# A change to a kernel

A Trainium2 kernel in raw Bass. Each change is traced through the code before it is run; then its result is given, and at the end why.

## The inputs

From the reference program:

~~~python
D_MODEL = 1024
BATCH = 1
SEQ = 512
DEPTH = 1
N_META = 16
ATT_HEADS = 4
ATT_HEAD_DIM = 64
ATT_V_DIM = 2 * ATT_HEAD_DIM
REC_HEADS = 4
REC_DK = 128
REC_DV = 128
ATT_WIDTH = ATT_HEADS * ATT_V_DIM
REC_WIDTH = REC_HEADS * REC_DV
MIX_WIDTH = ATT_WIDTH + REC_WIDTH
COL_SIZES = (
    ATT_HEADS * 2 * ATT_HEAD_DIM,
    ATT_HEADS * 2 * ATT_HEAD_DIM,
    ATT_WIDTH,
    REC_HEADS * REC_DK,
    REC_HEADS * REC_DK,
    REC_WIDTH,
    REC_WIDTH,
)
IN_COLS = sum(COL_SIZES)
SPLIT_POINTS = tuple(int(v) for v in np.cumsum(COL_SIZES)[:-1])
Q_BLOCK = 128
REC_CHUNK = 64
ROPE_THETA = 10000.0
PEER_HEADS = 8
PEER_QUERY_DIM = 256
N_KEYS = 128
N_EXPERTS = N_KEYS * N_KEYS
PEER_TOPK = 16
PEER_BLOCK = 128
EPS = 1e-6
EXPAND = 2
D_MIX = EXPAND * D_MODEL
D_SSD = D_MIX // 2
D_MLA = D_MIX - D_SSD
SSD_HEAD_DIM = 64
SSD_HEADS = D_SSD // SSD_HEAD_DIM
SSD_GROUPS = 2
SSD_HPG = SSD_HEADS // SSD_GROUPS
SSD_STATE = 128
CONV_WIDTH = 4
CHUNK = 128
MLA_HEADS = 8
D_FF = 2816
def setup_inputs(seed=0):
    out = dict(first_inputs(seed))
    for name, value in second_inputs(seed + 1).items():
        if name != "x":
            out[name + "_2"] = value
    return out
def setup_inputs(seed=0):
    import zlib
    import numpy as np
    out = dict(_drawn_inputs(seed))
    spreads = {}
    factors = {'rec_norm_w': 3.631,
     'diff_lambda_k2': 6.195,
     'diff_subln_w': 2.832,
     'final_norm_w': 2.75,
     'norm_ffn1_2': 2.745,
     'conv_b_2': 7.426,
     'd_skip_2': 28.158,
     'ssd_norm_w_2': 9.423,
     'q_norm_w_2': 8.0,
     'kv_norm_w_2': 3.312,
     'mla_norm_w_2': 9.015,
     'norm_ffn2_2': 3.38}
    for name, (base, spread) in spreads.items():
        noise = np.random.default_rng([zlib.crc32(name.encode()), seed]).standard_normal(out[name].shape)
        drawn = base * np.exp(spread * noise) if base else spread * noise
        out[name] = __import__('jax').numpy.asarray(drawn.astype(out[name].dtype))
    for name, factor in factors.items():
        out[name] = (out[name] * factor).astype(out[name].dtype)
    return out
~~~

## The kernel

This version passes the check below. Parts that the changes do not touch are left out, as marked.

~~~python
import math
from contextlib import ExitStack
import concourse.bass as bass
import numpy as np
from concourse import mybir
F32 = mybir.dt.float32
F32R = mybir.dt.float32r
U32 = mybir.dt.uint32
I32 = mybir.dt.int32
ALU = mybir.AluOpType
ACT = mybir.ActivationFunctionType
AX = mybir.AxisListType
P = 128
D = 1024
KC = D // P
T = 512
TT = T // P
NM = 16
NT = NM + T
HALF = NT // 2
BANK = 512
# ... lines 22 to 24 left out
AH, AHD, AV = 4, 64, 128
# ... lines 26 to 28 left out
PH, TOPK, NK = 8, 16, 128
# ... lines 30 to 34 left out
MH, NOPE, ROPE, MV = 8, 64, 32, 128
QKD = NOPE + ROPE
# ... lines 37 to 39 left out
        self.engine, self.semaphore, self.count, self.base = engine, semaphore, start, 0
    def link(self, instruction):
        self.count += 1
        instruction.then_inc(self.semaphore, 1)
        self.engine.wait_ge(self.semaphore, self.base + self.count)
class Core:
    def __init__(self, nc, ctx):
        self.nc, self.ctx, self.steps, self.sems = nc, ctx, {}, {}
    def sem(self, name):
        if name not in self.sems:
            self.sems[name] = [self.nc.alloc_semaphore(name=numbered(name)), 0]
        return self.sems[name][0]
# ... lines 52 to 55 left out
    def chain(self, engine, name):
        if name not in self.steps:
            self.steps[name] = Chain(engine, self.sem(name), 0)
        self.steps[name].engine = engine
        return self.steps[name]
class Signal:
    def __init__(self, core, name):
        self.core, self.name, self.handle = core, name, core.sem(name)
# ... lines 64 to 67 left out
        self.core.sems[self.name][1] = self.base + n
# ... lines 69 to 72 left out
def sbuf(nc, ctx, name, shape, dtype=F32):
    return ctx.enter_context(nc.sbuf_tensor(numbered(name), shape, dtype))
def psum(nc, ctx, name, shape):
    return ctx.enter_context(nc.psum_tensor(numbered(name), shape, F32))
# ... lines 77 to 84 left out
def norm_to_features(core, x, ident, feat, scale, bias=None, meta=None, rstd_out=None):
# ... lines 86 to 88 left out
    with ExitStack() as ctx:
# ... lines 90 to 92 left out
        diag = sbuf(nc, ctx, "norm_diag", [P, TT + 1, P])
# ... lines 94 to 99 left out
        tiles = [(x[:, t, :], P) for t in range(TT)]
# ... lines 101 to 105 left out
        def _(act):
            act.wait_ge(ss_clear.handle, ss_clear.at(1))
            for n, t in enumerate(range(SUMS_ACT)):
                if n:
                    act.wait_ge(sq_done.handle, sq_done.at(n))
                src, rows = tiles[t]
# ... lines 112 to 115 left out
            for f in range(KC):
                act.wait_ge(whole.handle, whole.at(f + 1))
                act.activation(feat.high[:, f, first:first + T], full[:, f % 4, :], ACT.Copy).then_inc(high.handle, 1)
        @block.vector
        def _(dve):
# ... lines 121 to 123 left out
            for n, t in enumerate(range(SUMS_ACT, n_tiles)):
                if n:
                    dve.wait_ge(sq_dve.handle, sq_dve.at(n))
                src, rows = tiles[t]
                dve.tensor_tensor_reduce(out=sq[0:rows, 1, :], in0=src, in1=src, scale=1.0, scalar=0.0, op0=ALU.mult,
                                         op1=ALU.add, accum_out=ss[0:rows, t:t + 1]).then_inc(sq_dve.handle, 1)
# ... lines 130 to 132 left out
            dve.reciprocal(rstd[:, 0:n_tiles], rstd[:, 0:n_tiles]).then_inc(ms_ready.handle, 1)
# ... lines 134 to 164 left out
        def _(pe):
            pe.wait_ge(diag_ready.handle, diag_ready.at(1))
            for f in range(KC):
                if f == 7:
                    pe.wait_ge(whole.handle, whole.at(1))
                for t in range(TT):
                    last = pe.matmul(banks[f % 7][:, t * P:(t + 1) * P], x[:, t, f * P:(f + 1) * P], diag[:, t, :],
                                     start=True, stop=True)
                last.then_inc(turned.handle, 1)
            if meta is not None:
                for f in range(KC):
                    last = pe.matmul(mbank[:, f * NM:(f + 1) * NM], meta[:, f * P:(f + 1) * P], diag[0:NM, TT, 0:NM],
# ... lines 177 to 181 left out
def load_first(core, t, dram):
    nc = core.nc
    with ExitStack() as ctx:
        loaded = core.sem("loaded")
# ... lines 186 to 190 left out
        dots, exps = core.sem("small_dots"), core.sem("small_exps")
        block = ctx.enter_context(nc.Block())
        n_loads = 12
        c_in = core.sem("c_in")
        @block.sync
        def _(sp):
            sp.dma_start(t.c_col[:, :], dram["c_2"]).then_inc(c_in, 16)
            sp.dma_start(t.meta[:, :], dram["meta_tokens"]).then_inc(loaded, 16)
            sp.dma_start(t.x[:, :, :], dram["x"].rearrange("o (t p) d -> p (o t) d", p=P)).then_inc(loaded, 16)
            sp.dma_start(t.ident[:, :], dram["ident"]).then_inc(loaded, 16)
# ... lines 201 to 203 left out
            for n, name in enumerate(("diff_lambda_q1", "diff_lambda_k1", "diff_lambda_q2", "diff_lambda_k2")):
                sp.dma_start(lam_in[:, n, :], dram[name].broadcast_to([P, AHD])).then_inc(loaded, 16)
            sp.dma_start(t.mixed_scale[:, 0:AH], dram["diff_subln_w"]).then_inc(loaded, 16)
            sp.dma_start(t.mixed_scale[:, AH:AH + RH], dram["rec_norm_w"]).then_inc(loaded, 16)
        @block.vector
        def _(dve):
            chain = core.chain(dve, "dve_step")
            dve.wait_ge(loaded, 16 * n_loads)
            for n in range(2):
                last = dve.tensor_tensor_reduce(out=lam_junk[:, n, :], in0=lam_in[:, 2 * n, :], in1=lam_in[:, 2 * n + 1, :],
                                                scale=1.0, scalar=0.0, op0=ALU.mult, op1=ALU.add,
                                                accum_out=lam_e[:, n:n + 1])
# ... lines 216 to 219 left out
            chain.link(dve.tensor_scalar(t.mixed_scale[:, 0:AH], t.mixed_scale[:, 0:AH], 1.0 - LAM0, None, ALU.mult))
            dve.wait_ge(exps, 2)
            chain.link(dve.tensor_tensor(t.neg_lam[:, :], lam_e[:, 1:2], lam_e[:, 0:1], ALU.subtract))
            chain.link(dve.tensor_scalar(t.neg_lam[:, :], t.neg_lam[:, :], -LAM0, None, ALU.add))
            chain.link(dve.tensor_tensor(lb_top[:, :], lb_in[:, 0, :], lb_in[:, 1, :], ALU.add))
            chain.link(dve.reciprocal(lb_top[:, :], lb_top[:, :]))
# ... lines 226 to 228 left out
        def _(act):
            act.wait_ge(c_in, 16)
            act.activation(t.c_col[:, :], t.c_col[:, :], ACT.Silu)
            act.wait_ge(dots, 1)
            act.activation(lam_e[:, :], lam_e[:, :], ACT.Exp).then_inc(exps, 1)
            act.activation(lb_in[:, :, :], lb_in[:, :, :], ACT.Exp).then_inc(exps, 1)
# ... lines 235 to 240 left out
def token_slabs(source, ranges, first, width=BANK):
    return [Slab(source[:, k:k + 2, :], True, ranges, list(range(first, first + len(ranges))), k, width)
            for k in range(0, KC, 2)]
def project(core, feat, slabs, moves, beside=None, beside_dve=None, before_moves=None, beside_act=None):
    nc = core.nc
    RAW, RING, BANKS = 3, 2, 8
    N = len(slabs)
    with ExitStack() as ctx:
        w_raw = sbuf(nc, ctx, "proj_raw", [P, RAW, D])
        w = Parts(core, ctx, "proj_w", [P, RING, D])
        banks = [psum(nc, ctx, f"proj_bank{i}", [P, BANK]) for i in range(BANKS)]
# ... lines 252 to 260 left out
        def _(sp):
            for n, slab in enumerate(slabs):
# ... lines 263 to 267 left out
        def _(pe):
            for n, slab in enumerate(slabs):
# ... lines 270 to 291 left out
        def _(act):
            def weights_high(n):
# ... lines 294 to 297 left out
                act.activation(w.high[:, n % RING, 0:taken(slab)], w_raw[:, n % RAW, 0:taken(slab)], ACT.Copy)\
# ... lines 299 to 302 left out
            for n, slab in enumerate(slabs):
                act.wait_ge(used.handle, used.at(n + 1))
                if n + 2 < N:
# ... lines 306 to 308 left out
                for e in (slab.outs if not slab.wide or slab.k0 == KC - 2 else []):
# ... lines 310 to 312 left out
                    for i, (dst, rows, cols) in enumerate(moves[e]):
                        last = act.activation(dst, banks[e % BANKS][rows, cols], ACT.Copy)
                    last.then_inc(moved.handle, 1)
                if beside_act is not None:
                    beside_act(act, n)
            out_done.total = closed
        @block.vector
        def _(dve):
            for n, slab in enumerate(slabs):
                dve.wait_ge(high.handle, high.at(n + 1))
                dve.tensor_tensor(w.low[:, n % RING, 0:taken(slab)], w_raw[:, n % RAW, 0:taken(slab)],
                                  w.high[:, n % RING, 0:taken(slab)].bitcast(F32), ALU.subtract).then_inc(low.handle, 1)
                if beside_dve is not None:
                    beside_dve(dve, n, moved)
        if beside is not None:
            beside(block)
        for i, ring in enumerate(w_in):
            ring.used(16 * len(range(i, N, RAW)))
# ... lines 331 to 338 stand in the diff
    for b in range(FBL):
        slabs.append(feature_slab(dram["w_in_f"], b, halves, len(moves)))
        moves += [[(t.fm[:, b, at:at + n], slice(0, P), slice(0, n))] for at, n in halves]
    for c in range(3):
        ranges = tiles + ([(0, P)] if c < 2 else [])
        slabs += token_slabs(dram["w_in_t"][c], ranges, len(moves))
        moves += [[(t.tm[:, c, tile, :], slice(0, P), slice(0, BANK))] for tile in range(TT)]
# ... lines 346 to 353 stand in the diff
        def beside(block):
            @block.gpsimd
            def _(pool):
                pool.memset(t.ada_acc[:, :], 0.0).then_inc(acc_clear, 1)
# ... lines 358 to 378 stand in the diff
    nc = core.nc
    with ExitStack() as ctx:
        turn = sbuf(nc, ctx, "turn", [P, P])
        cos = sbuf(nc, ctx, "cos", [P, NT])
        sin = sbuf(nc, ctx, "sin", [P, NT])
        swung = sbuf(nc, ctx, "swung", [P, 2, NT])
        bank = [psum(nc, ctx, f"rot_bank{i}", [P, 2, BANK]) for i in range(2)]
        tables, turned, swung_done = [core.sem(f"rope_{n}") for n in ("tables", "turned", "swung")]
        block = ctx.enter_context(nc.Block())
        @block.sync
        def _(sp):
            sp.dma_start(turn[:, :], dram["rope_turn"]).then_inc(tables, 16)
            sp.dma_start(cos[:, :], dram["rope_cos"]).then_inc(tables, 16)
            sp.dma_start(sin[:, :], dram["rope_sin"]).then_inc(tables, 16)
        @block.tensor
        def _(pe):
            pe.wait_ge(tables, 48)
            for b in range(2 * AH):
                if b >= 2:
                    pe.wait_ge(swung_done, b - 1)
                for half in range(2):
                    last = pe.matmul(bank[b % 2][:, half, 0:HALF], turn[:, :], t.fm[:, b, half * HALF:(half + 1) * HALF],
                                     start=True, stop=True)
                last.then_inc(turned, 1)
        @block.vector
        def _(dve):
            chain = core.chain(dve, "dve_step")
            for b in range(2 * AH):
                dve.wait_ge(turned, b + 1)
                dve.tensor_tensor(swung[:, b % 2, :].rearrange("p (a n) -> p a n", a=2), bank[b % 2][:, :, 0:HALF],
                                  sin[:, :].rearrange("p (a n) -> p a n", a=2), ALU.mult).then_inc(swung_done, 1)
                chain.link(dve.tensor_tensor(t.fm[:, b, :], t.fm[:, b, :], cos[:, :], ALU.mult))
                dve.wait_ge(swung_done, b + 1)
                chain.link(dve.tensor_tensor(t.fm[:, b, :], t.fm[:, b, :], swung[:, b % 2, :], ALU.add))
def first_attention(core, t, dram):
# ... lines 414 to 434 stand in the diff
        @block.tensor
# ... lines 436 to 455 stand in the diff
            def sums(u):
                h, i = units[u]
                pe.wait_ge(turned_moved, 2 * u + 2)
                if u >= 2:
                    pe.wait_ge(out_moved, u - 1)
                v = slice(h * AV, (h + 1) * AV)
                pe.matmul(out_bank[u % 2][:, :], w_meta[:, u % 2, :], t.tm_meta[:, 0, v], start=True, stop=False)
                for j in range(i + 1):
                    last = pe.matmul(out_bank[u % 2][:, :], w_turned[:, u % 2, j, :], t.tm[:, 0, j, v],
# ... lines 465 to 537 stand in the diff
    GATES = ((2, 0.5), (5, 1.0), (8, 0.5))
    Q, K = 2 * AH, 2 * AH + RH
    HALVES = [64, 32, 16, 8, 4, 2, 1]
    LV = len(HALVES)
    XR, BR = 3, 3
    W = RH * RK
    with ExitStack() as ctx:
        cum = sbuf(nc, ctx, "cum", [P, RH, NT])
        keep = sbuf(nc, ctx, "keep", [P, NT])
        row_i = sbuf(nc, ctx, "row_i", [P, P], I32)
        col_i = sbuf(nc, ctx, "col_i", [P, P], I32)
        apart_i = sbuf(nc, ctx, "apart_i", [P, P], I32)
        apart = sbuf(nc, ctx, "apart", [P, P])
        inside = sbuf(nc, ctx, "inside", [P, LV + 1, P])
        qe = sbuf(nc, ctx, "qe", [P, RH, NT])
# ... lines 553 to 555 left out
        pairs = t.fm[:, 0:TT, 0:W].rearrange("p n (h s) -> p n h s", s=P)
        keys = sbuf(nc, ctx, "keys_t", [P, 2, W])
        state = t.fm[:, TT:2 * TT, 0:W].rearrange("p m (h v) -> p m h v", v=RK)
        ones = sbuf(nc, ctx, "ones", [P, P])
        norm_w = sbuf(nc, ctx, "norm_w", [P, 3, KC])
        cols = psum(nc, ctx, "mod_cols", [P, 3, 2, KC])
        gate_bank = [psum(nc, ctx, f"mod_gate{i}", [P, BANK]) for i in range(2)]
        k_bank = psum(nc, ctx, "k_bank", [P, W])
        s_bank = psum(nc, ctx, "s_bank", [P, W])
        l_bank = [psum(nc, ctx, f"l_bank{i}", [P, RH, P]) for i in range(BR)]
        norms_in, ones_ready, cols_done, gates_done, gates_moved = [
            core.sem(f"mod_{n}") for n in ("norms_in", "ones", "cols", "gates", "gates_moved")]
        counted, apart_ready, told_apart, masks, sigmoids, gated, logs, cum_done, decays, exps, keys_ready = [
            core.sem(f"gla_{n}") for n in ("counted", "apart_ready", "told_apart", "masks", "sigmoids", "gated", "logs",
                                           "cum", "decays", "exps", "keys_ready")]
        diffs, halves_exp, xl_ready, l_done, l_moved = [
            core.sem(f"gla_{n}") for n in ("diffs", "halves_exp", "xl_ready", "l_done", "l_moved")]
        k_turned, k_moved, s_summed, s_ready, o_summed, o_moved = [
            core.sem(f"scan_{n}") for n in ("k_turned", "k_moved", "s_summed", "s_ready", "o_summed", "o_moved")]
        block = ctx.enter_context(nc.Block())
        q, k = t.fm[:, Q:Q + RH, :], t.fm[:, K:K + RH, :]
        def span(m):
            return slice(0, NM) if m == 0 else slice(NM + (m - 1) * P, NM + m * P)
        def size(m):
            return NM if m == 0 else P
# ... lines 581 to 584 left out
        def real(ap):
            return ap[:, :, NM:NT]
# ... lines 587 to 597 left out
        def _(act):
# ... lines 599 to 603 left out
            act.activation(qe[:, :, :], cum[:, :, :], ACT.Exp).then_inc(exps, 1)
            act.activation(e_last[:, :, :], cum[:, :, NM + P - 1:NM + 3 * P:P], ACT.Exp).then_inc(exps, 1)
            act.wait_ge(decays, 1)
            act.activation(kd[:, :, :], kd[:, :, :], ACT.Exp).then_inc(exps, 1)
            def halves(lv):
                act.wait_ge(diffs, lv + 1)
                act.activation(xl[:, lv % XR, :, :], xl[:, lv % XR, :, :], ACT.Exp).then_inc(halves_exp, 1)
            def move_gate(u):
                act.wait_ge(gates_done, u + 1)
                act.activation(t.gate[:, u // 2, (u % 2) * BANK:(u % 2 + 1) * BANK], gate_bank[u % 2][:, :], ACT.Copy,
                               scale=GATES[u // 2][1]).then_inc(gates_moved, 1)
            def move_keys(m):
# ... lines 616 to 618 left out
                act.activation(keys[0:size(m), m % 2, :], k_bank[0:size(m), :], ACT.Copy).then_inc(k_moved, 1)
# ... lines 620 to 629 left out
            for n in range(TT):
                act.wait_ge(o_summed, n + 1)
                act.activation(t.rec[:, n, :], gate_bank[n % 2][:, :], ACT.Copy).then_inc(o_moved, 1)
        @block.vector
        def _(dve):
# ... lines 635 to 637 left out
            chain.link(dve.memset(keep[:, NM:NT:P], 0.0))
# ... lines 639 to 641 left out
            for h in range(RH):
                last = dve.tensor_scalar(t.fm[:, K + h, :], t.fm[:, K + h, :], t.one_lb[:, h:h + 1], t.lb[:, h:h + 1],
# ... lines 644 to 656 left out
            dve.tensor_tensor(kd[:, :, 0:NM], cum[:, :, NM - 1:NM].broadcast_to([P, RH, NM]), cum[:, :, 0:NM], ALU.subtract)
# ... lines 658 to 717 left out
        def _(pe):
# ... lines 719 to 761 left out
            def outputs(n):
                pe.wait_ge(l_moved, LV * TT + n + 1)
                pe.wait_ge(s_ready, n + 1)
                if n >= 2:
                    pe.wait_ge(o_moved, n - 1)
                else:
                    pe.wait_ge(gates_moved, 6)
                for h in range(RH):
                    w = slice(h * RK, (h + 1) * RK)
                    out = gate_bank[n % 2][:, w]
                    pe.matmul(out, pairs[:, n, h, :], values(n + 1)[:, w], start=True, stop=False)
                    last = pe.matmul(out, qe[:, h, span(n + 1)], state[:, n, h, :], start=False, stop=True)
                last.then_inc(o_summed, 1)
# ... lines 775 to 790 left out
def first_merge(core, t, dram):
    nc = core.nc
    with ExitStack() as ctx:
# ... lines 794 to 798 left out
        w_loaded = [core.sem(f"w_out_in{i}") for i in range(2)]
        squared, ms_ready, rstd_ready, gates, scaled, turned, moved, out_done, out_used = [
            core.sem(f"merge_{n}") for n in ("squared", "ms", "rstd", "gates", "scaled", "turned", "moved", "out_done", "out_used")]
        sums = core.sem("merge_sums")
        block = ctx.enter_context(nc.Block())
        def half(tile, part):
# ... lines 805 to 810 left out
        def _(act):
            for tile in range(TT):
                if tile >= 2:
                    act.wait_ge(sums, tile - 1)
# ... lines 815 to 820 left out
            for f in range(KC):
                act.wait_ge(turned, f + 1)
                act.activation(feat[:, f, :], banks[f][:, :], ACT.Copy, scale=t.mixed_scale[:, f:f + 1]).then_inc(moved, 1)
        @block.vector
        def _(dve):
            chain = core.chain(dve, "dve_step")
            for tile in range(TT):
                dve.wait_ge(squared, 2 * tile + 2)
                dve.tensor_reduce(ss[:, tile, :], sq[:, tile % 2, :].rearrange("p (h v) -> p h v", v=P), AX.X, ALU.add)\
                   .then_inc(sums, 1)
            dve.wait_ge(sums, TT)
            chain.link(dve.tensor_scalar(ss[:, :, :], ss[:, :, :], 1.0 / P, EPS, ALU.mult, ALU.add))
            dve.reciprocal(ss[:, :, :], ss[:, :, :]).then_inc(ms_ready, 1)
# ... lines 834 to 852 left out
        def _(pe):
            pe.wait_ge(scaled, 2 * TT)
            for f in range(KC):
                for tile in range(TT):
                    src = half(tile, f // 4)[:, (f % 4) * P:(f % 4 + 1) * P]
# ... lines 858 to 868 left out
def norm_rows(core, t, w_dram, src, dst):
    nc = core.nc
    with ExitStack() as ctx:
# ... lines 872 to 890 left out
        def _(dve):
# ... lines 892 to 894 left out
            dve.reciprocal(ss[:, :], ss[:, :]).then_inc(ms_ready.handle, 1)
# ... lines 896 to 902 left out
def peer_queries(core, t, dram, feat, query, keys, hidden, rstd, scores_pad):
    slabs = [feature_slab(dram["peer_w_query"], b, [(0, T)], b) for b in range(2 * PH)]
    with ExitStack() as ctx:
        w = sbuf(core.nc, ctx, "ffn_norm_row", [P, D])
        loads = core.sem("peer_loads")
# ... lines 908 to 922 left out
def peer_scores(core, t, dram, query, keys, scores):
    nc = core.nc
    QB = 2 * PH
    with ExitStack() as ctx:
        sbank = [psum(nc, ctx, f"sbank{i}", [P, TT, NK]) for i in range(4)]
        s_done, s_moved, s_moved_act = [core.sem(f"peer_{n}") for n in ("s_done", "s_moved", "s_moved_act")]
# ... lines 929 to 939 left out
        def _(dve):
            for b in range(0, QB, 2):
                dve.wait_ge(s_done, b + 1)
                dve.tensor_copy(scores[:, :, b, :], sbank[b % 4][:, :, :]).then_inc(s_moved, 1)
        @block.scalar
        def _(act):
            for b in range(1, QB, 2):
                act.wait_ge(s_done, b + 1)
                act.activation(scores[:, :, b, :], sbank[b % 4][:, :, :], ACT.Copy).then_inc(s_moved_act, 1)
def peer_experts(core, t, dram, hidden, scores):
    nc = core.nc
    RING, UNITS, AHEAD = 8, TT * PH, 2
    SETS = AHEAD + 1
    with ExitStack() as ctx:
        rows = sbuf(nc, ctx, "rows", [P, RING, 2 * D])
        hid = sbuf(nc, ctx, "hid", [P, 3, RING])
        diag = sbuf(nc, ctx, "diag", [P, RING, P])
# ... lines 957 to 973 left out
        step_in = core.sem("step16_in")
        got = [core.sem(f"rows_in{i}") for i in range(RING)]
        routed, logits, exped, gated = [core.sem(f"peer_{n}") for n in ("routed", "logits", "exped", "gated")]
        dotted, diag_ready, slot_free, added = [core.sem(f"peer_{n}") for n in ("dotted", "diag_ready", "slot_free", "added")]
# ... lines 978 to 993 left out
        def _(dve):
# ... lines 995 to 1072 left out
            for unit in range(UNITS):
                tile = unit // PH
                steps = route(unit + AHEAD) if unit + AHEAD < UNITS else iter(())
                for k in range(TOPK):
# ... lines 1077 to 1079 left out
                    dve.tensor_tensor_reduce(out=rows[:, b, 0:D], in0=rows[:, b, 0:D], in1=hidden[:, tile, :],
                                             scale=1.0, scalar=0.0, op0=ALU.mult, op1=ALU.add,
                                             accum_out=hid[:, 0, b:b + 1]).then_inc(dotted, 1)
# ... lines 1083 to 1089 left out
        def _(act):
            chain = core.chain(act, "act_step")
            def exponentials(unit):
# ... lines 1093 to 1095 left out
                act.activation(soft[:, 1, :], soft[:, 0, :], ACT.Exp).then_inc(exped, 1)
            for unit in range(AHEAD):
                exponentials(unit)
            for unit in range(UNITS):
                act.wait_ge(gated, unit + 1)
                for k in range(TOPK):
# ... lines 1102 to 1105 left out
                    chain.link(act.activation(hid[:, 2, b:b + 1], hid[:, 1, b:b + 1], ACT.Copy,
                                              scale=gates[:, unit % SETS, k:k + 1]))
# ... lines 1108 to 1124 left out
def add_product(core, t, act_t, n_blocks, w_rows, gate):
    nc = core.nc
    RAW, RING = 3, 2
    with ExitStack() as ctx:
# ... lines 1129 to 1143 left out
        def _(act):
            for f in range(n_blocks):
# ... lines 1146 to 1149 left out
                act.activation(w.high[:, f % RING, :], w_raw[:, f % RAW, :], ACT.Copy).then_inc(high.handle, 1)
# ... lines 1151 to 1184 left out
def swiglu(core, t, scale, shift, gate, w_gate, w_up, w_down):
    nc = core.nc
    W = KC * P
    with ExitStack() as outer:
        act_t = Parts(core, outer, "act_t", [P, FB, T])
        with ExitStack() as ctx:
# ... lines 1191 to 1223 left out
            def _(act):
                def weights_high(f):
# ... lines 1226 to 1229 left out
                    act.activation(w.high[:, f % 2, :, :], w_raw[:, f % 2, :, :], ACT.Copy).then_inc(high.handle, 1)
                weights_high(0)
                weights_high(1)
                for f in range(FB):
# ... lines 1234 to 1238 left out
                    act.activation(act_t.high[:, f, :], silu[:, f % 2, :], ACT.Copy).then_inc(act_high.handle, 1)
# ... lines 1240 to 1264 left out
def second_projection(core, t, dram, feat, m):
# ... lines 1266 to 1268 left out
    rows, cols = slice(0, P), slice(0, BANK)
    tiles = [(tile * P, P) for tile in range(TT)]
# ... lines 1271 to 1277 left out
    with ExitStack() as ctx:
# ... lines 1279 to 1289 left out
        loads, conv_done, dt_stage, exp_stage, ang_ready = [
            core.sem(f"ssd_{n}") for n in ("loads", "conv", "dt_stage", "exp_stage", "ang_ready")]
# ... lines 1292 to 1297 left out
        for name, dst, at, width in (("w_z0", m.z, 0, BANK), ("w_z1", m.z, BANK, BANK), ("w_cq", m.latent, 0, QL),
                                     ("w_ckv", m.latent, QL, KVL)):
# ... lines 1300 to 1360 left out
        def beside_act(act, n):
# ... lines 1362 to 1365 left out
            if n == DT_EXP:
                act.wait_ge(dt_stage, 1)
                act.activation(soft[:, 0, :], soft[:, 0, :], ACT.Exp).then_inc(exp_stage, 1)
                act.activation(heads[:, 2:3], heads[:, 1:2], ACT.Exp).then_inc(exp_stage, 1)
# ... lines 1370 to 1377 left out
def ssd_prepare(core, t, dram, m):
    nc = core.nc
    XB = 8
    with ExitStack() as ctx:
# ... lines 1382 to 1386 left out
        bank = [psum(nc, ctx, f"prep_bank{i}", [P, BANK]) for i in range(4)]
        row_bank = [psum(nc, ctx, f"row_bank{i}", [P, TT, P]) for i in range(2)]
        small = psum(nc, ctx, "prep_small", [P, TT, 2, SH])
        consts, turned, moved_act, small_done, cb_done, cb_moved, rows_done, rows_used = [
            core.sem(f"prep_{n}") for n in ("consts", "turned", "moved_act", "small", "cb", "cb_moved", "rows",
                                            "rows_used")]
        diffs, exps, small_moved, ends, ends_exp = [
            core.sem(f"prep_{n}") for n in ("diffs", "exps", "small_moved", "ends", "ends_exp")]
# ... lines 1395 to 1467 left out
        def move(act, b):
            act.wait_ge(turned, b + 1)
            src = bank[b % 2][:, :].rearrange("p (c s) -> p c s", c=TT)
            dst = m.x_tok[:, :, b * P:(b + 1) * P] if b < XB else m.b_tok[:, :, b - XB, :]
            act.activation(dst, src, ACT.Copy).then_inc(moved_act, 1)
        @block.scalar
        def _(act):
            act.wait_ge(small_moved, 1)
            act.activation(m.e_cum[:, :, :], a_tok[:, :, 1, :], ACT.Exp)
            for r in range(SH):
                act.wait_ge(rows_used, r + 1)
                act.activation(m.between[:, r, :, :], m.between[:, r, :, :], ACT.Exp).then_inc(exps, 1)
# ... lines 1480 to 1483 left out
            act.activation(to_end[:, :, :], to_end[:, :, :], ACT.Exp).then_inc(ends_exp, 1)
def ssd_chunks(core, t, dram, m):
    nc = core.nc
    G = HPG * SHD
    with ExitStack() as ctx:
# ... lines 1489 to 1493 left out
        diag_done, carry_done, state_done, state_ready, y_used, carry_used = [
            core.sem(f"chunk_{n}") for n in ("diag", "carry", "state", "state_ready", "y_used", "carry_used")]
# ... lines 1496 to 1557 left out
def mla_projection(core, t, dram, m, a):
# ... lines 1559 to 1561 left out
    with ExitStack() as ctx:
# ... lines 1563 to 1571 left out
        bank = [psum(nc, ctx, f"mla_bank{i}", [P, BANK]) for i in range(8)]
        loads, squared, ms_ready, rstd, scaled, turned, moved, projected, proj_moved = [
            core.sem(f"mla_{n}") for n in ("loads", "squared", "ms", "rstd", "scaled", "turned", "moved", "projected",
                                           "proj_moved")]
        rot_done, swung_done, rotated, k_copied = [core.sem(f"mla_{n}") for n in ("rot_done", "swung", "rotated", "k_copied")]
        block = ctx.enter_context(nc.Block())
        NB = QK3 + KV2
        units = [("q", h, 0) for h in range(MH)] + [("k", h, 0) for h in range(MH)] + \
# ... lines 1580 to 1588 left out
        def _(act):
            n = 0
            for part, (lo, hi) in enumerate(((0, QL), (QL, QL + KVL))):
                for tile in range(TT):
# ... lines 1593 to 1595 left out
                    act.activation(sq[:, 0:hi - lo], m.latent[:, tile, lo:hi], ACT.Square,
                                   accum_out=ss[:, part, tile:tile + 1]).then_inc(squared, 1)
# ... lines 1598 to 1600 left out
            for f in range(NB):
                act.wait_ge(turned, f + 1)
                act.activation(lat_t[:, f, :], bank[f][:, :], ACT.Copy, scale=lat_norm[:, f:f + 1]).then_inc(moved, 1)
            for u, (kind, i, c) in enumerate(units):
                act.wait_ge(projected, u + 1)
                if kind == "q":
                    act.activation(a.q[:, i, :], bank[u % 5][0:QKD, :], ACT.Copy).then_inc(proj_moved, 1)
                elif kind == "k":
                    act.activation(a.k[0:NOPE, i, :], bank[u % 5][0:NOPE, :], ACT.Copy).then_inc(proj_moved, 1)
                else:
                    act.activation(a.v[:, i, c * BANK:(c + 1) * BANK], bank[u % 5][:, :], ACT.Copy).then_inc(proj_moved, 1)
        @block.vector
        def _(dve):
# ... lines 1614 to 1618 left out
            dve.reciprocal(ss[:, :, :], ss[:, :, :]).then_inc(ms_ready, 1)
# ... lines 1620 to 1624 left out
            for n in range(MH + 1):
                ap = m.k_rope[R, :] if n == 0 else a.q[R, n - 1, :]
                dve.wait_ge(rot_done, n + 1)
                dve.tensor_tensor(swung[R, n % 2, :], bank[5 + n % 2][R, :], m.sin[R, :], ALU.mult).then_inc(swung_done, 1)
# ... lines 1629 to 1640 left out
        def _(pe):
# ... lines 1642 to 1648 left out
            def rotate(n):
# ... lines 1650 to 1654 left out
                pe.matmul(bank[5 + n % 2][R, :], turn[R, :], ap, start=True, stop=True).then_inc(rot_done, 1)
# ... lines 1656 to 1676 left out
def mla_attention(core, t, dram, m, a):
    nc = core.nc
    scale = 1.0 / math.sqrt(QKD)
    units = [(h, i) for h in range(MH) for i in range(TT)]
    N = len(units)
    SR = 3
    with ExitStack() as ctx:
        mask = sbuf(nc, ctx, "mask2", [P, P])
        prob = sbuf(nc, ctx, "prob2", [P, 2, T])
        p_turned = sbuf(nc, ctx, "p_turned", [P, 2, TT, P])
        sq = sbuf(nc, ctx, "group_sq", [P, D // SG])
        stat = sbuf(nc, ctx, "stat2", [P, SR, 4])
        score = [psum(nc, ctx, f"score2_{i}", [P, T]) for i in range(SR)]
        turn_bank = [psum(nc, ctx, f"turn2_bank{i}", [P, TT, P]) for i in range(2)]
        out_bank = [psum(nc, ctx, f"out2_bank{i}", [P, MV]) for i in range(2)]
        group_squared, mask_in, scored, max_ready, exp_done, turned, turned_moved, summed, out_moved = [
            core.sem(f"mat_{n}") for n in ("group_squared", "mask_in", "scored", "max", "exp", "turned", "turned_moved", "summed", "out_moved")]
# ... lines 1694 to 1698 left out
        def _(pe):
            def scores(u):
                h, i = units[u]
                if u >= SR:
                    pe.wait_ge(exp_done, u - SR + 1)
                pe.matmul(score[u % SR][:, 0:(i + 1) * P], a.q[:, h, i * P:(i + 1) * P], a.k[:, h, 0:(i + 1) * P],
                          start=True, stop=True).then_inc(scored, 1)
            def turn(u):
                i = units[u][1]
                pe.wait_ge(exp_done, u + 1)
                if u >= 2:
                    pe.wait_ge(turned_moved, u - 1)
# ... lines 1711 to 1739 left out
        def _(act):
            for u, (h, i) in enumerate(units):
# ... lines 1742 to 1745 left out
                act.activation(prob[:, u % 2, 0:n], score[u % SR][:, 0:n], ACT.Exp, bias=stat[:, u % SR, 1:2], scale=scale,
                               accum_out=stat[:, u % SR, 2:3]).then_inc(exp_done, 1)
                if u >= 1:
                    out(act, u - 1)
                if u < SG * TT:
# ... lines 1751 to 1753 left out
                    act.activation(sq[:, :], m.y[:, tile, group * D // SG:(group + 1) * D // SG], ACT.Square,
                                   accum_out=m.ss[:, tile, group:group + 1]).then_inc(group_squared, 1)
            out(act, N - 1)
        @block.vector
        def _(dve):
# ... lines 1759 to 1768 left out
            for u, (h, i) in enumerate(units):
                n = (i + 1) * P
                dve.wait_ge(scored, u + 1)
                diag = score[u % SR][:, i * P:(i + 1) * P]
# ... lines 1773 to 1779 left out
def mix_features(core, t, dram, m, a, feat):
    nc = core.nc
    with ExitStack() as ctx:
# ... lines 1783 to 1837 left out
        def _(pe):
            pe.wait_ge(scaled_ssd, SG * TT)
            for f in range(2 * KC):
# ... lines 1841 to 1844 left out
                src = m.y if f < KC else a.out
# ... lines 1846 to 1900 left out
def build(nc, dram, out):
    NAMES.clear()
    with ExitStack() as ctx:
        core = Core(nc, ctx)
        t = Tensors()
        t.x = sbuf(nc, ctx, "x", [P, TT, D])
        t.ident = sbuf(nc, ctx, "ident", [P, P])
        t.scale = sbuf(nc, ctx, "mod_scale", [P, 3, KC])
# ... lines 1909 to 1937 left out
        with ExitStack() as peer:
            scores = sbuf(nc, peer, "scores", [P, TT * 2 * PH + 2, NK])
# ... lines 1940 to 2043 left out
    dram = {}
    for name, a in arrays.items():
        dram[name] = nc.dram_tensor(f"in_{name}", a.shape, mybir.dt.from_np(a.dtype), kind="ExternalInput").ap()
# ... lines 2047 to 2050 left out
~~~

## The check

Each version is built for the chip and then run in the instruction-level simulator with its race detector on. The run must end, and the outputs must be finite and agree with the reference within bounds. A version can fail by a data race, a semaphore race, a deadlock, NaN or inf, wrong values, a read of memory that it has not written, or a refusal by the build. The simulator fills memory that was never written with NaN and refuses most reads of bytes that still belong to an earlier tile.

## Change 1, to the kernel above

~~~diff
--- before.py
+++ after.py
@@ -331,8 +331,8 @@
         for s, n in ((high, N), (low, N), (used, N), (out_done, out_done.total), (moved, len(moves))):
             s.used(n)
 def first_projection(core, t, dram, feat):
-    FBL, ACH = 16, 1536
-    PARTS, PER_SLAB = 9 * D // ACH, 2
+    FBL, ACH, DEEP = 16, 768, 4
+    PARTS, PER_SLAB = 9 * D // ACH, 4
     halves = [(0, HALF), (HALF, HALF)]
     tiles = [(NM + tile * P, P) for tile in range(TT)]
     slabs, moves = [], []
@@ -346,8 +346,8 @@
         if c < 2:
             moves.append([(t.tm_meta[:, c, :], slice(0, NM), slice(0, BANK))])
     with ExitStack() as ctx:
-        ada = sbuf(core.nc, ctx, "ada", [P, 2, ACH])
-        ada_in = [core.sem(f"ada_in{i}") for i in range(2)]
+        ada = sbuf(core.nc, ctx, "ada", [P, DEEP, ACH])
+        ada_in = [core.sem(f"ada_in{i}") for i in range(DEEP)]
         ada_used, acc_clear, acc_bias = core.sem("ada_used"), core.sem("acc_clear"), core.sem("acc_bias")
         N = PARTS * KC
         assert N <= PER_SLAB * len(slabs)
@@ -358,21 +358,21 @@
                 pool.wait_ge(acc_clear, 1)
                 pool.dma_start(t.ada_acc[0:1, :], dram["b_ada_2"]).then_inc(acc_bias, 16)
                 for n in range(N):
-                    if n >= 2:
-                        pool.wait_ge(ada_used, n - 1)
+                    if n >= DEEP:
+                        pool.wait_ge(ada_used, n - DEEP + 1)
                     k, part = n // PARTS, n % PARTS
-                    pool.dma_start(ada[:, n % 2, :], dram["w_ada_2"][0, k * P:(k + 1) * P, part * ACH:(part + 1) * ACH])\
-                        .then_inc(ada_in[n % 2], 16)
+                    pool.dma_start(ada[:, n % DEEP, :], dram["w_ada_2"][0, k * P:(k + 1) * P, part * ACH:(part + 1) * ACH])\
+                        .then_inc(ada_in[n % DEEP], 16)
         def beside_dve(dve, slab, moved):
             for n in range(PER_SLAB * slab, min(N, PER_SLAB * (slab + 1))):
                 if n == 0:
                     dve.wait_ge(acc_bias, 16)
                 k, part = n // PARTS, n % PARTS
-                dve.wait_ge(ada_in[n % 2], 16 * (n // 2 + 1))
+                dve.wait_ge(ada_in[n % DEEP], 16 * (n // DEEP + 1))
                 if n >= PARTS:
                     dve.wait_ge(ada_used, n - PARTS + 1)
                 acc = t.ada_acc[:, part * ACH:(part + 1) * ACH]
-                dve.scalar_tensor_tensor(acc, ada[:, n % 2, :], t.c_col[:, k:k + 1], acc, ALU.mult, ALU.add)\
+                dve.scalar_tensor_tensor(acc, ada[:, n % DEEP, :], t.c_col[:, k:k + 1], acc, ALU.mult, ALU.add)\
                    .then_inc(ada_used, 1)
         project(core, feat, slabs, moves, beside, beside_dve)
 def rotate_first(core, t, dram):
@@ -414,21 +414,34 @@
     nc = core.nc
     scale = AHD ** -0.5
     units = [(h, i) for h in range(AH) for i in range(TT)]
+    N = len(units)
+    FIT = NM + (TT - 1) * P
     with ExitStack() as ctx:
         mask = sbuf(nc, ctx, "mask", [P, P])
         prob = sbuf(nc, ctx, "prob", [P, 2, 2, NT])
         weight = sbuf(nc, ctx, "weight", [P, 2, NT])
         w_turned = sbuf(nc, ctx, "w_turned", [P, 2, TT, P])
         w_meta = sbuf(nc, ctx, "w_meta", [NM, 2, P])
-        stat = sbuf(nc, ctx, "stat", [P, 2, 2, 4])
-        score = [psum(nc, ctx, f"score{i}", [P, 2 * BANK]) for i in range(2)]
+        stat = sbuf(nc, ctx, "stat", [P, 2, 2, 6])
+        score = [psum(nc, ctx, f"score{i}", [P, 2, BANK]) for i in range(2)]
+        over = psum(nc, ctx, "score_over", [P, 3, P])
         turn_bank = psum(nc, ctx, "turn_bank", [P, TT, P])
-        meta_bank = psum(nc, ctx, "meta_bank", [NM, P])
         out_bank = [psum(nc, ctx, f"out_bank{i}", [P, P]) for i in range(2)]
         mask_in = core.sem("mask_in")
         scored, max_ready, exp_done, weighed, turned, turned_moved, summed, out_moved = [
             core.sem(f"att_{n}") for n in ("scored", "max", "exp", "weighed", "turned", "turned_moved", "summed", "out_moved")]
         block = ctx.enter_context(nc.Block())
+        def pieces(u, half):
+            i = units[u][1]
+            n = NM + (i + 1) * P
+            bank = score[u % 2]
+            if n <= BANK:
+                return [(bank[:, half, 0:n], 0, n)]
+            return [(bank[:, half, 0:FIT], 0, FIT), (over[:, half, :], FIT, P)]
+        def long(u):
+            return units[u][1] == TT - 1
+        def meta_turned(u):
+            return over[0:NM, 2, :] if long(u) else turn_bank[0:NM, units[u][1] + 1, :]
         @block.sync
         def _(sp):
             sp.dma_start(mask[:, :], dram["causal"]).then_inc(mask_in, 16)
@@ -436,20 +449,20 @@
         def _(pe):
             def scores(u):
                 h, i = units[u]
+                if u >= 2:
+                    pe.wait_ge(exp_done, 2 * (u - 1))
                 for half in range(2):
-                    if u >= 1:
-                        pe.wait_ge(exp_done, 2 * (u - 1) + half + 1)
                     rows = slice(half * AHD, (half + 1) * AHD)
                     q = t.fm[rows, h, NM + i * P:NM + (i + 1) * P]
-                    pe.matmul(score[half][:, BANK - NM:BANK], q, t.fm[rows, AH + h, 0:NM], start=True, stop=True)
-                    pe.matmul(score[half][:, BANK:BANK + (i + 1) * P], q, t.fm[rows, AH + h, NM:NM + (i + 1) * P],
-                              start=True, stop=True).then_inc(scored, 1)
+                    for out, at, n in pieces(u, half):
+                        last = pe.matmul(out, q, t.fm[rows, AH + h, at:at + n], start=True, stop=True)
+                    last.then_inc(scored, 1)
             def turn(u):
                 h, i = units[u]
                 pe.wait_ge(weighed, u + 1)
                 if u >= 1:
                     pe.wait_ge(turned_moved, 2 * u)
-                pe.transpose(meta_bank[:, :], weight[:, u % 2, 0:NM], t.ident[:, :])
+                pe.transpose(meta_turned(u), weight[:, u % 2, 0:NM], t.ident[:, :])
                 for j in range(i + 1):
                     last = pe.transpose(turn_bank[:, j, :], weight[:, u % 2, NM + j * P:NM + (j + 1) * P], t.ident[:, :])
                 last.then_inc(turned, 1)
@@ -465,73 +478,78 @@
                                      start=False, stop=(j == i))
                 last.then_inc(summed, 1)
             scores(0)
-            for u in range(len(units)):
-                if u + 1 < len(units):
-                    scores(u + 1)
+            scores(1)
+            for u in range(N):
                 if u >= 1:
                     sums(u - 1)
                 turn(u)
-            sums(len(units) - 1)
+                if u + 2 < N:
+                    scores(u + 2)
+            sums(N - 1)
         def move_turned(act, u):
             i = units[u][1]
             act.wait_ge(turned, u + 1)
             if u >= 2:
                 act.wait_ge(summed, u - 1)
-            act.activation(w_meta[:, u % 2, :], meta_bank[:, :], ACT.Copy).then_inc(turned_moved, 1)
+            act.activation(w_meta[:, u % 2, :], meta_turned(u), ACT.Copy).then_inc(turned_moved, 1)
             act.activation(w_turned[:, u % 2, 0:i + 1, :], turn_bank[:, 0:i + 1, :], ACT.Copy).then_inc(turned_moved, 1)
         @block.scalar
         def _(act):
-            for u, (h, i) in enumerate(units):
-                n = NM + (i + 1) * P
+            for u in range(N):
                 for half in range(2):
-                    act.wait_ge(max_ready, 2 * u + half + 1)
+                    act.wait_ge(max_ready, 2 * u + (2 if long(u) else half + 1))
                     if u >= 2:
                         act.wait_ge(weighed, u - 1)
-                    act.activation(prob[:, u % 2, half, 0:n], score[half][:, BANK - NM:BANK - NM + n], ACT.Exp,
-                                   bias=stat[:, u % 2, half, 1:2], scale=scale,
-                                   accum_out=stat[:, u % 2, half, 2:3]).then_inc(exp_done, 1)
+                    for c, (src, at, n) in enumerate(pieces(u, half)):
+                        last = act.activation(prob[:, u % 2, half, at:at + n], src, ACT.Exp, bias=stat[:, u % 2, half, 1:2],
+                                              scale=scale, accum_out=stat[:, u % 2, half, 2 + c:3 + c])
+                    last.then_inc(exp_done, 1)
                 if u >= 1:
                     move_turned(act, u - 1)
-            move_turned(act, len(units) - 1)
+            move_turned(act, N - 1)
         @block.vector
         def _(dve):
             chain = core.chain(dve, "dve_step")
             dve.wait_ge(mask_in, 16)
             def maxima(u):
-                h, i = units[u]
-                n = NM + (i + 1) * P
                 for half in range(2):
-                    dve.wait_ge(scored, 2 * u + half + 1)
-                    diag = score[half][:, BANK + i * P:BANK + (i + 1) * P]
+                    own = stat[:, u % 2, half, :]
+                    dve.wait_ge(scored, 2 * u + (2 if long(u) else half + 1))
+                    parts = pieces(u, half)
+                    diag = parts[-1][0][:, parts[-1][2] - P:parts[-1][2]]
                     chain.link(dve.tensor_tensor(diag, diag, mask[:, :], ALU.add))
-                    chain.link(dve.reduce_max(stat[:, u % 2, half, 0:1], score[half][:, BANK - NM:BANK - NM + n], AX.X))
-                    dve.tensor_scalar(stat[:, u % 2, half, 1:2], stat[:, u % 2, half, 0:1], -scale, None, ALU.mult)\
-                       .then_inc(max_ready, 1)
+                    for c, (src, at, n) in enumerate(parts):
+                        last = dve.reduce_max(own[:, 4 * c:4 * c + 1], src, AX.X)
+                    chain.link(last)
+                    if len(parts) == 2:
+                        chain.link(dve.tensor_tensor(own[:, 0:1], own[:, 0:1], own[:, 4:5], ALU.max))
+                    dve.tensor_scalar(own[:, 1:2], own[:, 0:1], -scale, None, ALU.mult).then_inc(max_ready, 1)
             def weights(u):
                 h, i = units[u]
                 n = NM + (i + 1) * P
                 dve.wait_ge(exp_done, 2 * u + 2)
-                for half in range(2):
-                    chain.link(dve.reciprocal(stat[:, u % 2, half, 3:4], stat[:, u % 2, half, 2:3]))
-                chain.link(dve.tensor_tensor(stat[:, u % 2, 1, 3:4], stat[:, u % 2, 1, 3:4], t.neg_lam[:, :], ALU.mult))
+                own = stat[:, u % 2, :, :]
+                if len(pieces(u, 0)) == 2:
+                    chain.link(dve.tensor_tensor(own[:, :, 2:3], own[:, :, 2:3], own[:, :, 3:4], ALU.add))
+                chain.link(dve.reciprocal(own[:, :, 5:6], own[:, :, 2:3]))
+                chain.link(dve.tensor_tensor(own[:, 1, 5:6], own[:, 1, 5:6], t.neg_lam[:, :], ALU.mult))
                 if u >= 2:
                     dve.wait_ge(turned, u - 1)
-                chain.link(dve.tensor_scalar(weight[:, u % 2, 0:n], prob[:, u % 2, 0, 0:n], stat[:, u % 2, 0, 3:4],
-                                             None, ALU.mult))
-                dve.scalar_tensor_tensor(weight[:, u % 2, 0:n], prob[:, u % 2, 1, 0:n], stat[:, u % 2, 1, 3:4],
+                chain.link(dve.tensor_scalar(weight[:, u % 2, 0:n], prob[:, u % 2, 0, 0:n], own[:, 0, 5:6], None, ALU.mult))
+                dve.scalar_tensor_tensor(weight[:, u % 2, 0:n], prob[:, u % 2, 1, 0:n], own[:, 1, 5:6],
                                          weight[:, u % 2, 0:n], ALU.mult, ALU.add).then_inc(weighed, 1)
             def outputs(u):
                 h, i = units[u]
                 dve.wait_ge(summed, u + 1)
                 dve.tensor_copy(t.mixed[:, i, h * AV:(h + 1) * AV], out_bank[u % 2][:, :]).then_inc(out_moved, 1)
             maxima(0)
-            for u in range(len(units)):
-                if u + 1 < len(units):
+            for u in range(N):
+                if u + 1 < N:
                     maxima(u + 1)
                 weights(u)
                 if u >= 1:
                     outputs(u - 1)
-            outputs(len(units) - 1)
+            outputs(N - 1)
 def gated_scan(core, t, dram):
     nc = core.nc
     PARTS = ((0, 1), (3, 4), (6, 7))
~~~

### Trace

1. The hunks, in order.
   - `first_projection` constants: ACH 1536→768, new DEEP=4, PARTS 6→12, PER_SLAB 2→4.
   - `ada` goes from [P,2,1536] to [P,4,768]; `ada_in` has four semaphores instead of two.
   - The pool queue and `beside_dve` use n % DEEP and n // DEEP.
   - `first_attention` allocations: `stat` has 6 columns, `score[i]` is [P,2,BANK], new `over` [P,3,P], `meta_bank` is gone. Helpers `pieces`, `long` and `meta_turned` are added.
   - PE: score buffers alternate by unit instead of by half, and scores run two units ahead.
   - ACT: one or two Exp per half.
   - DVE: one or two maxima, sums merged, one reciprocal over both halves.

2. Do the `ada` counts fit? PARTS = 9216/768 = 12 and N = 96. There are 16 + 3·4 = 28 slabs, and 4·28 = 112 ≥ 96, so the assert holds. `ada` has 3072 floats per partition both before and after. The last DMA, n=95, has k=7, part=11, columns 8448:9216, inside 9·D.

3. Ring of four. DMAs 0–3 go without a wait. DMA 4 (slot 0) waits `ada_used` ≥ 1, so use 0 has finished. DMA 50 (slot 2) waits 47, uses 0..46, and use 46 is slot 2's last. DMA 95 waits 92, use 91 included. The reader waits `16 * (n // DEEP + 1)`: n=4 waits 32 on `ada_in[0]`, n=95 waits 384 on `ada_in[3]`. Could two DMAs in flight share one semaphore? No: DMA n follows use n-4, which followed the full count of DMA n-4.

4. The accumulator. Use 12 rereads part 0 and waits `ada_used` ≥ 1; use 95 waits 84, uses 0..83, and 83 is the last use of part 11. The first twelve read memset plus bias, closed by `acc_bias` 16 at n=0, whose DMA itself followed `acc_clear`. DVE waits only for DMAs that depend on earlier DVE uses, so no cycle arises. Two more semaphores are allocated; the total cannot be formed from printed lines.

5. PSUM space. Before: 4 score banks, turn, meta, out×2 = 8. After: 4, `over` (1536 B), turn, out×2 = 8. `gated_scan` likewise places a 192 B `cols` in front of full-bank tensors and totals eight, so one bank per small tensor fits. `stat` grows by 32 B.

6. Shapes. n is 144, 272, 400 and 528 for i = 0..3. Only 528 exceeds 512; it becomes 400 columns in the score bank and 128 in `over[:, half, :]`, with keys 0:400 and 400:528. Each output stays in a bank. `diag` for i=0 is columns 16:144, the unit's own tile; for i=3 it is all 128 columns of `over`. These agree with the mask. `meta_turned` for i=0..2 is `turn_bank[0:NM, i+1]`, at most index 3, outside j=0..i; for i=3 it is `over` slot 2.

7. Deadlock over two units of lookahead? PE issues scores(0), scores(1), then turn(0) waits `weighed` 1. DVE does maxima(0), maxima(1) (scored 1..4), then weights(0) on `exp_done` 2, supplied by ACT after max_ready 1, 2. PE scores(2) waits `exp_done` 2. sums(0) needs `turned_moved` 2, from ACT after exp(1), whose maxima exist. turn(1) needs `weighed` 2, after maxima(2), whose scores(2) are already issued. Middle trip u=6: sums(5) waits 12, produced after exp(6); exp(6) needs maxima(6), done in DVE trip 5, and `weighed` 5. turn(6) waits weighed 7; DVE reaches it through maxima(7), whose scores(7) were issued in PE trip 5 on `exp_done` 12. At the end, u=13 issues scores(15), u=14 and 15 issue none, and DVE's last maxima is 15. Every wait is supplied.

8. Reuse of score buffers. scores(u) waits `exp_done` 2(u-1): units 0..u-2, so the previous owner of `score[u%2]` has been read. DVE's earlier accesses precede `max_ready`, on which ACT waited. For short units the halves are separate banks, so DVE on half 1 may overlap ACT on half 0.

9. `over` is one bank holding both halves: can DVE touch it while PE or ACT does? For u=3, maxima waits scored 8 for both halves, and Exp waits max_ready 8 for both. So PE, DVE and ACT take turns. turn(3) writes slot 2 after weighed 4, which follows exp_done 8. ACT's move_turned(3) reads it after turned 4. The next writer is scores(7), issued after turn(5); turn(4) had already waited `turned_moved` 8. Unit 7's slot-2 write in turn(7) likewise follows weighed 8. No cross-engine overlap remains.

10. PE against PE in `over`. Half 0 contracts partitions 0:64 and half 1 64:128, so two different row tiles write the same bank and quadrants with no semaphore between. The Trainium skill's PSUM page says writes from different row tiles into one bank at the same time collide and software must keep them apart. The old code gave each half its own tensor. Between `over[:,0]` and `over[:,1]` stands half 1's 400-column matmul on the same row tile as the latter; matmuls start and complete in program order, the TensorE page states. `over[:,0]` streams 128 columns and must complete before that 400-column one does, while `over[:,1]` must stream behind it through the same rows. Overlap is therefore unlikely, though drain time is not counted exactly and no wait forbids it. Bytes are disjoint. This stays the open risk.

11. Written bits: every score and transpose in `over` and `turn_bank` is a single start-and-stop write, so clearing bits loses no partial sum. Accumulating groups are only in `out_bank`, unchanged.

12. `turn_bank` now also holds short meta. turn(u) waits `turned_moved` 2u, both ACT copies of u-1, so the new meta address is covered. `w_meta` reuse still waits `summed` u-1.

13. `stat` columns: 0 max, 1 bias, 2–3 sums, 4 second max, 5 reciprocal. maxima(u+1) rewrites the slot of u-1 after weights(u-1), which had waited exp_done 2u. exp(u+1) rewrites columns 2–3 after `weighed` u, so their DVE readers are done. Column 3 is read only when `pieces` gives two, exactly when ACT writes it; column 4 likewise.

14. Same-engine dependencies. The mask add is linked before the maxima. The two reduce_max write different columns and the second is linked; VectorE's queue is strict FIFO, so its completion covers the first. The max merge, sum merge, reciprocal over [P,2,1] and neg_lam product are all linked. The two Exp write disjoint `prob` columns and separate accumulators, with the increment on the second; ScalarE too is FIFO. Both Exp share one bias, so their sums add correctly. Operands are fp32 in SBUF or PSUM, at most one PSUM input each.

15. `weight` reuse: `turned` u-1 covers turn(u-2). Both halves are normalised by column 5, with neg_lam on half 1 only, as before.

16. Weighing: rings, counts, shapes and waits close, and values are unchanged apart from rounding. The riskiest new access is the shared `over` bank: between engines it is closed by the `2 if long(u)` waits and turn(4)'s `turned_moved` wait, between row tiles only by matmul order with a 400-column matmul in between. The forecast is a pass, with a bank conflict as the main alternative.

Verdict before the run: it passes the check (chance of passing: 83 in 100).

### Result

The version failed with a data race.

~~~text
PsumBankConflict: PSUM bank conflict (core 0): PE WRITE(score_over) and the earlier PE WRITE(score_over) both use PSUM bank 4, partitions 0-31, and nothing orders them: the earlier instruction is PE instruction #1175 and engine PE is only synchronized with PE instructions through #1168. PSUM collision: two Tensor Engine matmuls from different row tiles (stationary operands at SBUF partitions 0 and 64, tiling mode 64x128) write the same PSUM bank quadrant (partitions 0-127 and 0-127) without ordering. The PE array runs different row tiles of one tiling mode concurrently; on trn2 this is NRT error 1004 (PSUM_COLLISION) at 4 or more fp32 columns per matmul and silently wrong sums at 1-2 columns.
Prior Instruction I-2344 :  PE Matmult out=[dt.float32@score_over_set:[[384, 128], [1, 128]]] in=[dt.float32@fm_set+2512:[[8448, 64], [1, 128]], dt.float32@fm_set+400:[[8448, 64], [1, 128]]] start_tensor_calc=True stop_tensor_calc=True tile_size=(64, 128) tile_position=(0, 0)  update:S[att_scored]++1
Current Instruction I-2346 :  PE Matmult out=[dt.float32@score_over_set+128:[[384, 128], [1, 128]]] in=[dt.float32@fm_set+543184:[[8448, 64], [1, 128]], dt.float32@fm_set+541072:[[8448, 64], [1, 128]]] start_tensor_calc=True stop_tensor_calc=True tile_size=(64, 128) tile_position=(64, 0)  update:S[att_scored]++1
~~~

## Trying a fix

Step 10 named this open risk: the message's `score_over` writes, I-2344 at row tile (0, 0) and I-2346 at (64, 0), are a long unit's two 128-column pieces in bank 4. PE needs half 0's `att_scored` increment before half 1's write; only that matmul must wait.

~~~diff
--- before.py
+++ after.py
@@ -456,4 +456,6 @@
                     q = t.fm[rows, h, NM + i * P:NM + (i + 1) * P]
                     for out, at, n in pieces(u, half):
+                        if half and at:
+                            pe.wait_ge(scored, 2 * u + 1)
                         last = pe.matmul(out, q, t.fm[rows, AH + h, at:at + n], start=True, stop=True)
                     last.then_inc(scored, 1)
~~~

For a long unit `scored` reaches 2u+1 when half 0's `over` matmul completes, so half 1's write starts after it. That increment is already issued, so PE cannot deadlock, and half 1's own increment follows the wait. No space or semaphore is added. The other accesses to `over` are separated by the waits of step 9. A second fault could still show later in the run, in the reused `stat` columns or `turn_bank`; a pass is likely. Chance of passing: 88 in 100.

The patched version passed the check.

The run confirms that the wait orders the pair and shows no second fault; the patched version was not run on a chip. The patch cures the fault: `scored` 2u+1 is the increment on half 0's `over` matmul. It gives up any overlap of the two `over` writes in the four units with i=3. A wait at the top of the half loop would also hold back the 400-column matmul.

## Why change 1 failed

The rule that decides is in the message and on the Trainium skill's PSUM page: different row tiles must not write one bank at the same time, and software must order them. Disjoint columns do not help.

In the kernel before the change, each half had its own `score[half]` of two banks, so the row tiles never shared a bank.

On a chip: not run. The page gives error 1004 at four or more columns when such writes overlap; this pair has 128. A 400-column matmul on half 1's row tile lies between them, and whether they would still overlap is not settled.

The trace in hindsight. Step 10 found the exact pair and the missing wait, then set it aside: "Overlap is therefore unlikely, though drain time is not counted exactly and no wait forbids it." It let a likely gap in time, from program order and a 400-column matmul, weigh as ordering. The TensorE page says that matmuls of different row tiles run concurrently though they start and complete in order, and the PSUM page asks software for synchronization; the check reports a pair when "nothing orders them". `rows = slice(half * AHD, (half + 1) * AHD)`, the one-bank `over` and the absence of any PE wait inside the half loop showed that nothing orders the pair in any unit with i=3.

Step 16 repeated the error by accepting "only by matmul order" as a closing. The deciding numbers of steps 2, 3, 7, 8, 9 and 13 hold, and the patched version passed with one wait added.

To carry over. When a change packs outputs of matmuls of one tiling mode whose operands start at different SBUF partitions (0 and 64 here) into the same quadrant of one PSUM bank, look for a completion wait, direct or through another engine, or an explicit drain, that orders the two row tiles' writes; disjoint columns, program order or a long matmul in between do not replace it.
